# A change to a kernel

A Trainium2 kernel in Tile. Each change is traced through the code before it is run; then its result is given, and at the end why.

## The inputs

From the reference program:

~~~python
D_MODEL = 1024
BATCH = 1
SEQ = 1024
DEPTH = 1
DEC_BATCH = 8
DEC_SEQ = 4
PAST_LEN = 8192
PAGE_SIZE = 128
D_MIX = D_MODEL
D_POOL = D_MIX // 4
POOL_WINDOWS = (2, 4, 8, 16)
POOL_GROUPS = len(POOL_WINDOWS)
POOL_GC = D_POOL // POOL_GROUPS
POOL_PAST = max(POOL_WINDOWS) - 1
D_SCONV = (D_MIX - D_POOL) // 2
D_CCONV = D_MIX - D_POOL - D_SCONV
SCONV_K = 3
CCONV_K = 31
FFN_K = 3
D_FF = ((8 * D_MODEL // 3 + 127) // 128) * 128
D_IN = D_POOL + 3 * D_SCONV + 2 * D_CCONV
EPS = 1e-6
kernel_name = "hybrid_pool_shortconv_conformer_decoder_step"
_drawn_inputs = setup_inputs
def setup_inputs(seed: int = 0) -> dict:
    key = jax.random.key(seed)
    ks = iter(jax.random.split(key, 32))
    def nrm(shape, s):
        return jax.random.normal(next(ks), shape, jnp.float32) * s
    return {
        "x_prompt": nrm((BATCH, SEQ, D_MODEL), 1.0),
        "x_sample": nrm((DEC_BATCH, DEC_SEQ, D_MODEL), 1.0),
        "c_prompt": nrm((BATCH, D_MODEL), 1.0),
        "c_sample": nrm((DEC_BATCH, D_MODEL), 1.0),
        "state_pool": nrm((DEPTH, DEC_BATCH, POOL_PAST, D_POOL), 1.0),
        "state_sconv": nrm((DEPTH, DEC_BATCH, SCONV_K - 1, D_SCONV), 1.0),
        "state_cconv": nrm((DEPTH, DEC_BATCH, CCONV_K - 1, D_CCONV), 0.5),
        "state_ffn": nrm((DEPTH, DEC_BATCH, FFN_K - 1, 2 * D_FF), 1.0),
        "w_ada": nrm((DEPTH, D_MODEL, 6 * D_MODEL), 0.5 * D_MODEL ** -0.5),
        "b_ada": nrm((DEPTH, 6 * D_MODEL), 0.01),
        "g_mix_pre": 1.0 + nrm((DEPTH, D_MODEL), 0.05),
        "g_mix_post": 1.0 + nrm((DEPTH, D_MODEL), 0.05),
        "g_ffn_pre": 1.0 + nrm((DEPTH, D_MODEL), 0.05),
        "g_ffn_post": 1.0 + nrm((DEPTH, D_MODEL), 0.05),
        "w_in": nrm((DEPTH, D_MODEL, D_IN), D_MODEL ** -0.5),
        "pool_w": nrm((DEPTH, POOL_GROUPS, POOL_GC, POOL_GC), POOL_GC ** -0.5),
        "pool_scale": 1.0 + nrm((DEPTH, D_POOL), 0.1),
        "sconv_w": nrm((DEPTH, SCONV_K, D_SCONV), SCONV_K ** -0.5),
        "cconv_w": nrm((DEPTH, CCONV_K, D_CCONV), CCONV_K ** -0.5),
        "cconv_b": nrm((DEPTH, D_CCONV), 0.01),
        "cln_g": 1.0 + nrm((DEPTH, D_CCONV), 0.05),
        "cln_b": nrm((DEPTH, D_CCONV), 0.01),
        "w_out": nrm((DEPTH, D_MIX, D_MODEL), D_MIX ** -0.5),
        "w_up": nrm((DEPTH, D_MODEL, 2 * D_FF), D_MODEL ** -0.5),
        "ffn_conv_w": nrm((DEPTH, FFN_K, 2 * D_FF), FFN_K ** -0.5),
        "w_down": nrm((DEPTH, D_FF, D_MODEL), D_FF ** -0.5),
    }
def setup_inputs(seed=0):
    import zlib
    import numpy as np
    out = dict(_drawn_inputs(seed))
    spreads = {}
    factors = {'b_ada': 2.889,
     'g_mix_post': 3.58,
     'g_ffn_post': 3.922,
     'pool_scale': 3.739,
     'cconv_b': 8.0,
     'cln_g': 8.0,
     'cln_b': 60.472}
    for name, (base, spread) in spreads.items():
        noise = np.random.default_rng([zlib.crc32(name.encode()), seed]).standard_normal(out[name].shape)
        drawn = base * np.exp(spread * noise) if base else spread * noise
        out[name] = __import__('jax').numpy.asarray(drawn.astype(out[name].dtype))
    for name, factor in factors.items():
        out[name] = (out[name] * factor).astype(out[name].dtype)
    return out
~~~

## The kernel

This version passes the check below. Parts that the changes do not touch are left out, as marked.

~~~python
from contextlib import ExitStack
import numpy as np
import concourse.bass as bass
import concourse.tile as tile
from concourse import mybir
from concourse.masks import make_identity
from concourse._compat import with_exitstack
F32 = mybir.dt.float32
F32R = mybir.dt.float32r
AF = mybir.ActivationFunctionType
ALU = mybir.AluOpType
PSUM = bass.MemoryType.PSUM
P = 128
D = 1024
KT = D // P
NPR = 1024
NS, ST = 8, 4
T = NPR + NS * ST
CW = T // 3
NT = 9
FF = 2816
FT = FF // P
EPS = 1e-6
M_POOL, M_HB, M_BG, M_CG, M_AC, M_BC = 0, 2, 5, 8, 11, 14
POOL_W = (2, 4, 8, 16)
PP, SP_, CP = 15, 2, 30
# ... lines 27 to 30 left out
PAR_OFF = {}
_o = 0
for _n, _w in PAR_LAYOUT:
    PAR_OFF[_n] = (_o, _w)
    _o += _w
NPAR = _o
def tile_rows(i):
    return P if i < 8 else NS * ST
@with_exitstack
def body(ctx: ExitStack, tc: tile.TileContext, a, o):
    nc = tc.nc
    act, dve, pool, pe, sync = nc.scalar, nc.vector, nc.gpsimd, nc.tensor, nc.sync
    const = ctx.enter_context(tc.tile_pool(name="const", bufs=1))
    stream = ctx.enter_context(tc.tile_pool(name="stream", bufs=2))
    small = ctx.enter_context(tc.tile_pool(name="small", bufs=4))
    bd_cm = tc.tile_pool(name="bd", bufs=1, reuse_waits="tile")
# ... lines 47 to 49 left out
    par = const.tile([P, NPAR], F32, name="par")
    sync.dma_start(par, a["par"])
    def pr(name, i=None):
        off, w = PAR_OFF[name]
        return par[:, off:off + w] if i is None else par[:, off + i:off + i + 1]
    scT = const.tile([P, KT, 32], F32, name="scT")
    pool.memset(scT, 0.0)
    act.activation(scT[:, :, 0:9], cT, AF.Silu)
    ident = const.tile([P, P], F32, name="ident")
# ... lines 59 to 65 stand in the diff
    aT = [const.tile([P, KT, 9], F32, name=f"aT{i}") for i in range(2)]
    bT = [const.tile([P, KT, 9], F32, name=f"bT{i}") for i in range(2)]
    x1d = tc.dram_tile([T, D], F32, name="x1d")
# ... lines 69 to 74 stand in the diff
        raw = stream.tile([P, 1024], F32, name="raw")
        hi = stream.tile([P, 1024], F32R, name="whi")
        lo = stream.tile([P, 1024], F32R, name="wlo")
        if shape == 3:
            sync.dma_start(raw.rearrange("p (k m) -> p k m", m=P), src)
        else:
            sync.dma_start(raw, src)
        act.copy(hi, raw)
        dve.tensor_tensor(out=lo, in0=raw, in1=hi.bitcast(F32), op=ALU.subtract)
        if shape == 3:
            return hi.rearrange("p (k m) -> p k m", m=P), lo.rearrange("p (k m) -> p k m", m=P)
        return hi, lo
    def rstd_of(ss, rows, scale):
        ms = small.tile([P, 1], F32, name="ms")
        dve.tensor_scalar(out=ms[:rows], in0=ss[:rows], scalar1=scale, scalar2=EPS, op0=ALU.mult, op1=ALU.add)
        r = small.tile([P, 1], F32, name="rs")
        pool.tensor_tensor(out=r[:rows], in0=ms[:rows], in1=nhalf[:rows, 0:1], op=ALU.pow)
        return r
    def ada_chunk(wpool, blk, j):
# ... lines 94 to 96 left out
        ps = psb()
# ... lines 98 to 103 left out
        pt = psb()
        pe.transpose(pt[:, 0:P], ad, ident)
        pv = pt[:, 0:P].rearrange("p (g r) -> p g r", r=32)
        off = PAR_OFF[bname][0]
        bias = par[:, off + 4 * j:off + 4 * j + 4].unsqueeze(2).broadcast_to([P, 4, 9])
        goff = PAR_OFF[gname][0]
        gb = par[:, goff + 2 * j:goff + 2 * j + 2].unsqueeze(2).broadcast_to([P, 2, 9])
        dve.tensor_tensor(out=bT[blk][:, 2 * j:2 * j + 2, :], in0=pv[:, 0:2, 0:9], in1=bias[:, 0:2], op=ALU.add)
        tmp = wpool.tile([P, 2, 9], F32, name="adt")
        dve.tensor_tensor(out=tmp, in0=pv[:, 2:4, 0:9], in1=bias[:, 2:4], op=ALU.add)
        dve.scalar_tensor_tensor(out=aT[blk][:, 2 * j:2 * j + 2, :], in0=tmp, scalar=1.0, in1=gb,
                                 op0=ALU.add, op1=ALU.mult)
    hh = bd.tile([P, KT, T], F32R, name="hh")
# ... lines 117 to 172 stand in the diff
        return t.rearrange("p (c n) -> p c n", n=CW)
    def ps_parts(ps):
        return (ps[:, 0:2, 0:CW], ps[:, 2, 0:320], ps[:, 2, 320:CW].rearrange("p (s t) -> p s t", t=ST))
    def flat_parts(t):
        return (t[:, 0:704].rearrange("p (c n) -> p c n", n=CW), t[:, 704:NPR],
                t[:, NPR:T].rearrange("p (s t) -> p s t", t=ST))
    def ext_parts(e, past):
        w = past + ST
        return (e[:, past:past + 704].rearrange("p (c n) -> p c n", n=CW), e[:, past + 704:past + NPR],
                e[:, past + NPR:past + NPR + NS * w].rearrange("p (s w) -> p s w", w=w)[:, :, past:w])
    def ext_state(e, past):
        w = past + ST
        return e[:, past + NPR:past + NPR + NS * w].rearrange("p (s w) -> p s w", w=w)[:, :, 0:past]
    def ext_new(e, past):
        w = past + ST
        return e[:, NPR:NPR + 9 * w].rearrange("p (s w) -> p s w", w=w)[:, :, 0:past]
# ... lines 189 to 194 stand in the diff
            e = p1.tile([P, NPR + 9 * (CP + ST)], F32, name=f"cext{t}")
            pool.memset(e[:, 0:CP], 0.0)
            sync.dma_start(ext_state(e, CP), a["st_cc"][t])
            cext.append(e)
        sst = p1.tile([P, 3, NS, SP_], F32, name="sst")
        sync.dma_start(sst, a["st_sc"])
# ... lines 201 to 255 stand in the diff
            pool.memset(u[:, 0:PP], 0.0)
            sync.dma_start(ext_state(u, PP), a["st_p"][p])
            for d, s in zip(ext_parts(u, PP), ps_parts(ps)):
                act.copy(d, s)
# ... lines 260 to 265 stand in the diff
            allr = slice(0, 128)
            if p == 0:
                dbl(B, u, 1, 1, lo_)
                dbl(A, u, 1, 1, hi_)
                dbl(B, A, 2, 3, hi_)
                halves = ((lo_, B, 2), (hi_, B, 4))
            else:
                dbl(A, u, 1, 1, allr)
                dbl(B, A, 2, 3, allr)
                dbl(A, B, 4, 7, allr)
                dbl(B, A, 8, 15, hi_)
                halves = ((lo_, A, 8), (hi_, B, 16))
            pl = w1056()
            fo = PAR_OFF["pfix"][0] + 16 * p
            for rows, S, w in halves:
                dve.tensor_tensor(out=S[rows, PP:PP + 16], in0=S[rows, PP:PP + 16], in1=par[rows, fo:fo + 16], op=ALU.mult)
                dve.scalar_tensor_tensor(out=pl[rows, 0:NPR], in0=S[rows, PP:PP + NPR], scalar=1.0 / w,
# ... lines 283 to 313 stand in the diff
                ch = p1.tile([P, 2, 2048], F32, name="adaw")
                sync.dma_start(ch, a["adag"][c])
                for kk in range(2):
                    k = 2 * c + kk
                    for j in range(4):
                        pe.matmul(g[32 * j:32 * j + 32, :], lhsT=scT[:, k, :], rhs=ch[:, kk, 512 * j:512 * (j + 1)],
                                  start=(k == 0), stop=(k == KT - 1), tile_position=(0, 32 * j))
            gb = w1056()
# ... lines 322 to 364 stand in the diff
        Gs = wpool.tile([NS * ST, D], F32, name="Gs", bufs=1)
        sync.dma_start(G, gd[0:1, which * D:(which + 1) * D].broadcast_to([P, D]))
        sync.dma_start(Gs, gd[1:9, which * D:(which + 1) * D].unsqueeze(1).broadcast_to([NS, ST, D]))
        return G, Gs
    def y_split(wpool, src, k, g):
        hi = wpool.tile([P, 384], F32R, name="yhi", bufs=4)
        lo = wpool.tile([P, 384], F32R, name="ylo", bufs=4)
        n = 384 if g < 2 else 256
        s = src[:, k, 384 * g:384 * g + n]
# ... lines 374 to 381 left out
    def proj_k(ps, i, g, ys, wk, first, last):
        hi, lo = ys
        whi, wlo = wk
        cs = slice(P * (i - 3 * g), P * (i - 3 * g) + P)
        if i == 8:
            passes = ((hi, whi), (hi, wlo))
        else:
            passes = ((hi, whi), (lo, whi), (hi, wlo))
        for n, (s, w) in enumerate(passes):
            for c in range(2):
                pe.matmul(ps[:, c, :], lhsT=s[:, cs], rhs=w[:, 512 * c:512 * (c + 1)],
                          start=(first and n == 0), stop=(last and n == len(passes) - 1))
    def post(wpool, i, ps, G, Gs, xsrc):
        rows = tile_rows(i)
# ... lines 396 to 402 stand in the diff
            dve.tensor_tensor(out=t[0:32], in0=pf[0:32], in1=t[0:32], op=ALU.add)
            src, g = t[0:32], Gs
# ... lines 405 to 422 stand in the diff
                if k not in res:
                    hi = p2.tile([P, D], F32R, name=f"rh{k}", bufs=1)
                    lo = p2.tile([P, D], F32R, name=f"rl{k}", bufs=1)
                    raw = stream.tile([P, 1024], F32, name="raw")
                    sync.dma_start(raw, a["w_out"][k])
                    act.copy(hi, raw)
                    dve.tensor_tensor(out=lo, in0=raw, in1=hi.bitcast(F32), op=ALU.subtract)
                    res[k] = (hi, lo)
                return res[k]
# ... lines 432 to 486 stand in the diff
    with tc.tile_pool(name="p3", bufs=1, reuse_waits="tile") as p3:
        fst = p3.tile([P, 2 * FT, 9, 2], F32, name="fst")
        sync.dma_start(fst, a["st_f"])
        exts = []
        for i in range(2):
# ... lines 492 to 501 stand in the diff
            act.activation(acc[:, 0:1072], e[:, 2:1074], AF.Copy, scale=par[:, wo + 2:wo + 3])
            for k in (1, 0):
                dve.scalar_tensor_tensor(out=acc[:, 0:1072], in0=e[:, k:k + 1072], scalar=par[:, wo + k:wo + k + 1],
# ... lines 505 to 530 stand in the diff
    psB_cm.__exit__(None, None, None)
    psD = ctx.enter_context(tc.tile_pool(name="psD", bufs=4, space=PSUM, reuse_waits="tile"))
    p4 = ctx.enter_context(tc.tile_pool(name="p4", bufs=2, reuse_waits="tile"))
    G, Gs = load_gate(p4, 1)
    for g in range(3):
        tiles = (3 * g, 3 * g + 1, 3 * g + 2) if g < 2 else (8, 6, 7)
        pss = {}
        blocks = [(0, 1)] + [(k,) for k in range(2, FT - 2)] + [(FT - 2, FT - 1)]
        for blk in blocks:
            yw = [(k, y_split(p4, ff, k, g), split_stream(a["w_down"][k], 2)) for k in blk]
            for i in tiles:
                if i not in pss:
                    pss[i] = psD.tile([P, 2, 512], F32, name="psd")
                for k, ys, wk in yw:
# ... lines 545 to 551 stand in the diff
    "x": (T, D), "cT": (P, KT, 9), "par": (P, NPAR), "ada": (2, 4, P, KT, 512), "adag": (4, P, 2, 2048),
    "gateb": (P, 512), "gateg": (P, 512), "w_in": (17, P, KT, P), "w_out": (KT, P, D), "w_up": (2 * FT, P, KT, P),
    "w_down": (FT, P, D), "pw": (P, 2, P), "st_cc": (3, P, NS, CP), "st_sc": (P, 3, NS, SP_), "st_p": (2, P, NS, PP),
    "st_f": (P, 2 * FT, 9, 2),
}
OUTS = {
    "y": (T, D), "n_p": (2, P, 9, PP), "n_sc": (P, 3, 9, SP_), "n_cc": (3, P, 9, CP), "n_f": (P, 2 * FT, 9, 2),
}
# ... lines 560 to 562 left out
def lay_out(i):
# ... lines 564 to 581 left out
    par = {}
    for n, (s, q) in (("b1", (bs[0], bs[1])), ("b2", (bs[3], bs[4]))):
        par[n] = np.stack([feat(s).reshape(P, 4, 2), feat(q).reshape(P, 4, 2)], 2).reshape(P, 16)
# ... lines 585 to 599 left out
    pw = np.zeros((P, 2, P), f32)
# ... lines 601 to 627 left out
    pp, sp = state(res["out_n_p"], True, PP)
    psc, ssc = state(res["out_n_sc"], False, SP_)
    pcc, scc = state(res["out_n_cc"], True, CP)
    pf, sf = state(res["out_n_f"], False, 2)
    return (y[None, 0:NPR], y[NPR:].reshape(NS, ST, D), pp, psc, pcc, pf, sp, ssc, scc, sf)
~~~

## The check

Each version is built for the chip and then run in the instruction-level simulator with its race detector on. The run must end, and the outputs must be finite and agree with the reference within bounds. A version can fail by a data race, a semaphore race, a deadlock, NaN or inf, wrong values, a read of memory that it has not written, or a refusal by the build. The simulator fills memory that was never written with NaN and refuses most reads of bytes that still belong to an earlier tile. Tile gives a tile its slot at its first write; tiles of one tag take their slots in the order in which the code first writes them, while other ready work may be reordered; a deadlock over slots is found when the kernel is built. The race detector takes semaphore waits and drains, with what follows from them, as order. Queue order serves between TensorE's matmuls and transposes, except in the row-tile case below; on another engine it does not order a compute instruction's write after an earlier compute instruction's read, whatever the distance. It also counts as data races, when nothing orders them, two engines on one PSUM bank and 32-partition quadrant, reads included; two matmuls from different row tiles of one tiling mode into one bank and quadrant; and two Pool instructions in which different Q7 cores both read or both write the same 16 partitions, the cores being counted from each operand's start partition. A wait on an engine's compute instruction covers its earlier compute instructions. Most reads of SBUF or PSUM bytes last written under another tensor's name are refused, padding included.

## Change 1, to the kernel above

~~~diff
--- before.py
+++ after.py
@@ -59,7 +59,7 @@
     make_identity(nc, ident)
     ones = const.tile([P, P], F32, name="ones")
     dve.memset(ones, 1.0 / 384.0)
-    one1 = const.tile([1, P], F32, name="one1")
+    one1 = const.tile([P, P], F32, name="one1")
     dve.memset(one1, 1.0)
     nhalf = const.tile([P, 11], F32, name="nhalf")
     dve.memset(nhalf, -0.5)
@@ -69,6 +69,11 @@
     gd = tc.dram_tile([9, 2048], F32, name="gd")
     psB_cm = tc.tile_pool(name="psB", bufs=2, space=PSUM)
     psB = psB_cm.__enter__()
+    psA_cm = tc.tile_pool(name="psA", bufs=2, space=PSUM, reuse_waits="tile")
+    psA = psA_cm.__enter__()
+    ctx.enter_context(tc.manual_schedule(engines={mybir.EngineType.PE}))
+    def psa():
+        return psA.tile([P, 3, 512], F32, name="psa")
     def psb():
         return psB.tile([P, 512], F32, name="psb")
     def split_stream(src, shape):
@@ -117,56 +122,63 @@
     hl = bd.tile([P, KT, T], F32R, name="hl")
     ya_cm = tc.tile_pool(name="ya", bufs=1, side="right")
     ya = ya_cm.__enter__()
+    lnp_cm = tc.tile_pool(name="lnp", bufs=1, side="right")
+    lnp = lnp_cm.__enter__()
     yb = ya.tile([P, KT, T], F32, name="yb")
-    with tc.tile_pool(name="p0", bufs=2) as p0:
-        for i in range(NT):
-            rows = tile_rows(i)
-            xt = p0.tile([P, D], F32, name="xt", bufs=3)
-            sync.dma_start(xt[:rows], a["x"][i * P:i * P + rows, :])
-            junk = p0.tile([P, D], F32, name="junk", bufs=1)
-            ss = small.tile([P, 1], F32, name="ss")
-            act.activation(junk[:rows], xt[:rows], AF.Square, accum_out=ss[:rows])
-            r = rstd_of(ss, rows, 1.0 / D)
-            xn = p0.tile([P, D], F32, name="xn")
-            dve.tensor_scalar(out=xn[:rows], in0=xt[:rows], scalar1=r[:rows], scalar2=None, op0=ALU.mult)
-            for q in range(2):
-                pt = psb()
-                pv = pt.rearrange("p (k n) -> p k n", n=P)[:, :, 0:rows]
-                for kk in range(4):
-                    k = 4 * q + kk
-                    pe.transpose(pv[:, kk, :], xn[:rows, k * P:(k + 1) * P], ident[:rows, :rows])
-                dst = yb[:, 4 * q:4 * q + 4, i * P:i * P + rows]
-                if q == 0:
-                    act.copy(dst, pv)
-                else:
-                    dve.tensor_copy(dst, pv)
-        for j in range(4):
-            ada_chunk(p0, 0, j)
-            for k in (2 * j, 2 * j + 1):
-                dve.tensor_scalar(out=yb[:, k, 0:NPR], in0=yb[:, k, 0:NPR], scalar1=aT[0][:, k, 0:1],
-                                  scalar2=bT[0][:, k, 0:1], op0=ALU.mult, op1=ALU.add)
-            sv = yb[:, 2 * j:2 * j + 2, NPR:T].rearrange("p k (s t) -> p k s t", t=ST)
-            for op, m in ((ALU.mult, aT[0]), (ALU.add, bT[0])):
-                mb = m[:, 2 * j:2 * j + 2, 1:9].unsqueeze(3).broadcast_to([P, 2, NS, ST])
-                dve.tensor_tensor(out=sv, in0=sv, in1=mb, op=op)
-            for k in (2 * j, 2 * j + 1):
-                act.copy(hh[:, k, :], yb[:, k, :])
-                dve.tensor_tensor(out=hl[:, k, :], in0=yb[:, k, :], in1=hh[:, k, :].bitcast(F32), op=ALU.subtract)
-    psA_cm = tc.tile_pool(name="psA", bufs=2, space=PSUM, reuse_waits="tile")
-    psA = psA_cm.__enter__()
-    def psa():
-        return psA.tile([P, 3, 512], F32, name="psa")
-    def mm_k(ps, hi, lo, k, nk, ah, al, cs=(0, 1, 2)):
-        for n, (w, h) in enumerate(((hi, ah), (hi, al), (lo, ah))):
+    p0_cm = tc.tile_pool(name="p0", bufs=2)
+    p0 = p0_cm.__enter__()
+    for i in range(NT):
+        rows = tile_rows(i)
+        xt = p0.tile([P, D], F32, name="xt", bufs=3)
+        sync.dma_start(xt[:rows], a["x"][i * P:i * P + rows, :])
+        junk = p0.tile([P, D], F32, name="junk", bufs=1)
+        ss = small.tile([P, 1], F32, name="ss")
+        act.activation(junk[:rows], xt[:rows], AF.Square, accum_out=ss[:rows])
+        r = rstd_of(ss, rows, 1.0 / D)
+        xn = p0.tile([P, D], F32, name="xn")
+        dve.tensor_scalar(out=xn[:rows], in0=xt[:rows], scalar1=r[:rows], scalar2=None, op0=ALU.mult)
+        for q in range(2):
+            pt = psb()
+            pv = pt.rearrange("p (k n) -> p k n", n=P)[:, :, 0:rows]
+            for kk in range(4):
+                k = 4 * q + kk
+                pe.transpose(pv[:, kk, :], xn[:rows, k * P:(k + 1) * P], ident[:rows, :rows])
+            dst = yb[:, 4 * q:4 * q + 4, i * P:i * P + rows]
+            if q == 0:
+                act.copy(dst, pv)
+            else:
+                dve.tensor_copy(dst, pv)
+    def make_h(j):
+        for k in (2 * j, 2 * j + 1):
+            dve.tensor_scalar(out=yb[:, k, 0:NPR], in0=yb[:, k, 0:NPR], scalar1=aT[0][:, k, 0:1],
+                              scalar2=bT[0][:, k, 0:1], op0=ALU.mult, op1=ALU.add)
+        sv = yb[:, 2 * j:2 * j + 2, NPR:T].rearrange("p k (s t) -> p k s t", t=ST)
+        for op, m in ((ALU.mult, aT[0]), (ALU.add, bT[0])):
+            mb = m[:, 2 * j:2 * j + 2, 1:9].unsqueeze(3).broadcast_to([P, 2, NS, ST])
+            dve.tensor_tensor(out=sv, in0=sv, in1=mb, op=op)
+        for k in (2 * j, 2 * j + 1):
+            act.copy(hh[:, k, :], yb[:, k, :])
+            dve.tensor_tensor(out=hl[:, k, :], in0=yb[:, k, :], in1=hh[:, k, :].bitcast(F32), op=ALU.subtract)
+    def mm_k(ps, w, k, ah, al, cs=(0, 1, 2)):
+        hi, lo = w
+        for n, (wt, h) in enumerate(((hi, ah), (hi, al), (lo, ah))):
             for c in cs:
-                pe.matmul(ps[:, c, 0:CW], lhsT=w[:, k, :], rhs=h[:, k, c * CW:(c + 1) * CW],
-                          start=(k == 0 and n == 0), stop=(k == nk - 1 and n == 2))
-    def mm_tile(src):
-        hi, lo = split_stream(src, 3)
-        ps = psa()
-        for k in range(KT):
-            mm_k(ps, hi, lo, k, KT, hh, hl)
-        return ps
+                pe.matmul(ps[:, c, 0:CW], lhsT=wt[:, k, :], rhs=h[:, k, c * CW:(c + 1) * CW],
+                          start=(k == 0 and n == 0), stop=(k == KT - 1 and n == 2))
+    ada_chunk(p0, 0, 0)
+    make_h(0)
+    w_b, w_a = split_stream(a["w_in"][M_BC], 3), split_stream(a["w_in"][M_AC], 3)
+    ps_b, ps_a = psa(), psa()
+    for j in range(1, 4):
+        ada_chunk(p0, 0, j)
+        make_h(j)
+        for k in (2 * j - 2, 2 * j - 1):
+            mm_k(ps_b, w_b, k, hh, hl)
+            mm_k(ps_a, w_a, k, hh, hl)
+    for ps, w in ((ps_b, w_b), (ps_a, w_a)):
+        for k in (6, 7):
+            mm_k(ps, w, k, hh, hl)
+    p0_cm.__exit__(None, None, None)
     def flat(ps):
         return ps[:, :, 0:CW]
     def v3(t):
@@ -189,6 +201,43 @@
     def acc_parts(t):
         v = t[:, 1026:1026 + 48].rearrange("p (s w) -> p s w", w=6) if t.shape[1] >= 1074 else None
         return (t[:, 0:704].rearrange("p (c n) -> p c n", n=CW), t[:, 704:NPR], v[:, :, 0:ST])
+    sq_rows = lnp.tile([P, CW], F32, name="row")
+    rs_rows = lnp.tile([P, CW], F32, name="row2")
+    def ln_mean():
+        for c in range(3):
+            yv = yb[:, 5:8, c * CW:(c + 1) * CW]
+            pm = psb()
+            for j in range(3):
+                pe.matmul(pm[:, 0:CW], lhsT=ones, rhs=yv[:, j, :], start=(j == 0), stop=(j == 2))
+            dve.tensor_tensor(out=yv, in0=yv, in1=pm[:, 0:CW].unsqueeze(1).broadcast_to([P, 3, CW]), op=ALU.subtract)
+    def ln_var():
+        pv = psb()
+        for c in range(3):
+            rw = slice(32 * c, 32 * c + 1)
+            for j in range(3):
+                sq = lnp.tile([P, CW], F32, name="sq", bufs=2)
+                act.activation(sq, yb[:, 5 + j, c * CW:(c + 1) * CW], AF.Square)
+                pe.matmul(pv[rw, 0:CW], lhsT=ones[:, 0:1], rhs=sq, start=(j == 0), stop=(j == 2), tile_position=(0, 32 * c))
+        for c in range(3):
+            rw = slice(32 * c, 32 * c + 1)
+            act.copy(sq_rows[rw, :], pv[rw, 0:CW])
+            vt = small.tile([32, 11], F32, name="vt")
+            sync.dma_start(vt, sq_rows[rw, :])
+            dve.tensor_scalar(out=vt, in0=vt, scalar1=EPS, scalar2=None, op0=ALU.add)
+            rt = small.tile([32, 11], F32, name="rt")
+            pool.tensor_tensor(out=rt, in0=vt, in1=nhalf[0:32, :], op=ALU.pow)
+            sync.dma_start(rs_rows[rw, :], rt)
+    def ln_apply():
+        for c in range(3):
+            yv = yb[:, 5:8, c * CW:(c + 1) * CW]
+            rw = slice(32 * c, 32 * c + 1)
+            pr_ = psb()
+            pe.matmul(pr_[:, 0:CW], lhsT=one1[rw, :], rhs=rs_rows[rw, :], start=True, stop=True, tile_position=(32 * c, 0))
+            dve.tensor_tensor(out=yv, in0=yv, in1=pr_[:, 0:CW].unsqueeze(1).broadcast_to([P, 3, CW]), op=ALU.mult)
+            for j in range(3):
+                act.activation(yv[:, j, :], yv[:, j, :], AF.Silu, scale=pr("clg", j), bias=pr("clb", j))
+    man_cm = tc.manual_schedule(engines={mybir.EngineType.DVE, mybir.EngineType.Activation})
+    man_cm.__enter__()
     with tc.tile_pool(name="p1", bufs=1, reuse_waits="tile") as p1:
         cext = []
         for t in range(3):
@@ -201,55 +250,43 @@
         pw = p1.tile([P, 2, P], F32, name="pw")
         sync.dma_start(pw, a["pw"])
         nsc = p1.tile([P, 3, 9, SP_], F32, name="nsc")
+        cscr = p1.tile([P, 992], F32, name="cscr")
         def w1056():
             return p1.tile([P, T], F32, name="w1056", bufs=3)
         def glu(t, ps_b, ps_a):
             sg = w1056()
             act.activation(v3(sg), flat(ps_b), AF.Sigmoid)
+            yield
             for d, s, g in zip(ext_parts(cext[t], CP), ps_parts(ps_a), flat_parts(sg)):
                 dve.tensor_tensor(out=d, in0=s, in1=g, op=ALU.mult)
+            y, off = yb[:, 5 + t, :], PAR_OFF["cw"][0] + 31 * t
+            act.activation(y[:, 0:NPR], cext[t][:, 0:NPR], AF.Identity, scale=par[:, off:off + 1], bias=pr("cb", t))
             sync.dma_start(o["n_cc"][t], ext_new(cext[t], CP))
+            yield
         def conv31(t):
             e, y = cext[t], yb[:, 5 + t, :]
             off = PAR_OFF["cw"][0] + 31 * t
-            act.activation(y[:, 0:NPR], e[:, 0:NPR], AF.Identity, scale=par[:, off:off + 1], bias=pr("cb", t))
+            ev = e[:, CP + NPR:CP + NPR + NS * 34].rearrange("p (s w) -> p s w", w=34)
+            scr = cscr[:, 0:992].rearrange("p (s t k) -> p s t k", t=ST, k=31)
+            wb = par[:, off:off + 31].unsqueeze(1).broadcast_to([P, NS, 31])
+            for u in range(ST):
+                dve.tensor_tensor(out=scr[:, :, u, :], in0=ev[:, :, u:u + 31], in1=wb, op=ALU.mult)
+            yield
+            ys = y[:, NPR:T]
+            dve.tensor_reduce(out=ys.rearrange("p (s t) -> p s t", t=ST), in_=scr, op=ALU.add, axis=mybir.AxisListType.X)
+            dve.tensor_scalar(out=ys, in0=ys, scalar1=pr("cb", t), scalar2=None, op0=ALU.add)
+            yield
             for k in range(1, 31):
                 dve.scalar_tensor_tensor(out=y[:, 0:NPR], in0=e[:, k:k + NPR], scalar=par[:, off + k:off + k + 1],
                                          in1=y[:, 0:NPR], op0=ALU.mult, op1=ALU.add)
-            ev = e[:, CP + NPR:CP + NPR + NS * 34].rearrange("p (s w) -> p s w", w=34)
-            scr = w1056()[:, 0:992].rearrange("p (s t k) -> p s t k", t=ST, k=31)
-            wb = par[:, off:off + 31].unsqueeze(1).broadcast_to([P, NS, 31])
-            for u in range(ST):
-                dve.tensor_tensor(out=scr[:, :, u, :], in0=ev[:, :, u:u + 31], in1=wb, op=ALU.mult)
-            ys = y[:, NPR:T]
-            dve.tensor_reduce(out=ys.rearrange("p (s t) -> p s t", t=ST), in_=scr, op=ALU.add, axis=mybir.AxisListType.X)
-            dve.tensor_scalar(out=ys, in0=ys, scalar1=pr("cb", t), scalar2=None, op0=ALU.add)
-        def layernorm():
-            for c in range(3):
-                yv = yb[:, 5:8, c * CW:(c + 1) * CW]
-                pm = psb()
-                for j in range(3):
-                    pe.matmul(pm[:, 0:CW], lhsT=ones, rhs=yv[:, j, :], start=(j == 0), stop=(j == 2))
-                dve.tensor_tensor(out=yv, in0=yv, in1=pm[:, 0:CW].unsqueeze(1).broadcast_to([P, 3, CW]), op=ALU.subtract)
-                sq = v3(w1056())
-                act.activation(sq, yv, AF.Square)
-                pvv = psb()
-                for j in range(3):
-                    pe.matmul(pvv[0:1, 0:CW], lhsT=ones[:, 0:1], rhs=sq[:, j, :], start=(j == 0), stop=(j == 2))
-                row = p1.tile([1, CW], F32, name="row", bufs=2)
-                act.copy(row, pvv[0:1, 0:CW])
-                vt = small.tile([32, 11], F32, name="vt")
-                sync.dma_start(vt, row)
-                dve.tensor_scalar(out=vt, in0=vt, scalar1=EPS, scalar2=None, op0=ALU.add)
-                rt = small.tile([32, 11], F32, name="rt")
-                pool.tensor_tensor(out=rt, in0=vt, in1=nhalf[0:32, :], op=ALU.pow)
-                row2 = p1.tile([1, CW], F32, name="row2", bufs=2)
-                sync.dma_start(row2, rt)
-                pr_ = psb()
-                pe.matmul(pr_[:, 0:CW], lhsT=one1, rhs=row2, start=True, stop=True)
-                dve.tensor_tensor(out=yv, in0=yv, in1=pr_[:, 0:CW].unsqueeze(1).broadcast_to([P, 3, CW]), op=ALU.mult)
-                for j in range(3):
-                    act.activation(yv[:, j, :], yv[:, j, :], AF.Silu, scale=pr("clg", j), bias=pr("clb", j))
+                yield
+        convs = []
+        def fill(n):
+            while n > 0 and convs:
+                if next(convs[0], 0) == 0:
+                    convs.pop(0)
+                else:
+                    n -= 1
         def pool_tile(p, ps):
             L = PP + NPR + NS * (PP + ST)
             u = p1.tile([P, L + ST], F32, name="pu")
@@ -260,6 +297,7 @@
             sync.dma_start(o["n_p"][p], ext_new(u, PP))
             A = p1.tile([P, L], F32, name="pA")
             B = p1.tile([P, L], F32, name="pB")
+            fill(1)
             def dbl(dst, src, s, f, rows):
                 dve.tensor_tensor(out=dst[rows, f:L], in0=src[rows, f:L], in1=src[rows, f - s:L - s], op=ALU.add)
             lo_, hi_ = slice(0, 64), slice(64, 128)
@@ -283,31 +321,12 @@
                                          in1=u[rows, PP:PP + NPR], op0=ALU.mult, op1=ALU.subtract)
                 dve.scalar_tensor_tensor(out=flat_parts(pl)[2][rows], in0=ext_parts(S, PP)[2][rows], scalar=1.0 / w,
                                          in1=ext_parts(u, PP)[2][rows], op0=ALU.mult, op1=ALU.subtract)
-            for c in range(3):
-                pp = psb()
-                pe.matmul(pp[:, 0:CW], lhsT=pw[:, p, :], rhs=pl[:, c * CW:(c + 1) * CW], start=True, stop=True)
-                act.activation(yb[:, p, c * CW:(c + 1) * CW], pp[:, 0:CW], AF.Copy, scale=pr("psc", p))
-        def conv3(e, w_off, acc):
-            act.activation(acc[:, 0:1072], e[:, 2:1074], AF.Copy, scale=par[:, w_off + 2:w_off + 3])
-            for k in (1, 0):
-                dve.scalar_tensor_tensor(out=acc[:, 0:1072], in0=e[:, k:k + 1072], scalar=par[:, w_off + k:w_off + k + 1],
-                                         in1=acc[:, 0:1072], op0=ALU.mult, op1=ALU.add)
-        def sconv(t, ps_h, get_cg, get_bg):
-            hb = w1056()
-            act.copy(v3(hb), flat(ps_h))
-            z = p1.tile([P, 1078], F32, name="zext", bufs=2)
-            pool.memset(z[:, 0:2], 0.0)
-            act.copy(ext_state(z, SP_), sst[:, t])
-            ps_c = get_cg()
-            for d, s, g in zip(ext_parts(z, SP_), ps_parts(ps_c), flat_parts(hb)):
-                dve.tensor_tensor(out=d, in0=s, in1=g, op=ALU.mult)
-            acc = p1.tile([P, 1074], F32, name="sacc")
-            conv3(z, PAR_OFF["sw"][0] + 3 * t, acc)
-            dve.tensor_copy(nsc[:, t], ext_new(z, SP_))
-            ps_b = get_bg()
-            for d, s, g in zip(flat_parts(yb[:, 2 + t, :]), ps_parts(ps_b), acc_parts(acc)):
-                dve.tensor_tensor(out=d, in0=s, in1=g, op=ALU.mult)
-        gps = None
+            def project():
+                for c in range(3):
+                    pp = psb()
+                    pe.matmul(pp[:, 0:CW], lhsT=pw[:, p, :], rhs=pl[:, c * CW:(c + 1) * CW], start=True, stop=True)
+                    act.activation(yb[:, p, c * CW:(c + 1) * CW], pp[:, 0:CW], AF.Copy, scale=pr("psc", p))
+            return project
         def gates():
             g = psb()
             for c in range(4):
@@ -322,43 +341,125 @@
             gg = w1056()
             sync.dma_start(gb[:, 0:512], a["gateb"])
             sync.dma_start(gg[:, 0:512], a["gateg"])
-            dve.tensor_tensor(out=gb[:, 0:512], in0=g, in1=gb[:, 0:512], op=ALU.add)
-            dve.tensor_tensor(out=gb[:, 0:512], in0=gb[:, 0:512], in1=gg[:, 0:512], op=ALU.mult)
-            for j in range(4):
-                sync.dma_start(gd[:, 512 * j:512 * (j + 1)], gb[32 * j:32 * j + 9, 0:512])
-        def w_in(m):
-            return mm_tile(a["w_in"][m])
-        (bh, bl), (ah_, al_) = split_stream(a["w_in"][M_BC], 3), split_stream(a["w_in"][M_AC], 3)
-        ps_b, ps_a = psa(), psa()
-        for k in range(6):
-            mm_k(ps_b, bh, bl, k, KT, hh, hl)
-            mm_k(ps_a, ah_, al_, k, KT, hh, hl)
-        for k in (6, 7):
-            mm_k(ps_b, bh, bl, k, KT, hh, hl)
-        for k in (6, 7):
-            mm_k(ps_a, ah_, al_, k, KT, hh, hl)
-        BG = -100000
-        glu(0, ps_b, ps_a)
-        with tc.high_priority(offset=BG):
-            conv31(0)
-        for t in (1, 2):
-            ps_b = w_in(M_BC + t)
-            ps_a = w_in(M_AC + t)
-            glu(t, ps_b, ps_a)
-            with tc.high_priority(offset=BG):
-                conv31(t)
-        with tc.high_priority(offset=BG):
-            layernorm()
+            def out():
+                dve.tensor_tensor(out=gb[:, 0:512], in0=g, in1=gb[:, 0:512], op=ALU.add)
+                dve.tensor_tensor(out=gb[:, 0:512], in0=gb[:, 0:512], in1=gg[:, 0:512], op=ALU.mult)
+                for j in range(4):
+                    sync.dma_start(gd[:, 512 * j:512 * (j + 1)], gb[32 * j:32 * j + 9, 0:512])
+            return out
+        seq = [M_BC + 1, M_AC + 1, M_BC + 2, M_AC + 2, M_POOL, M_POOL + 1]
+        for t in range(3):
+            seq += [M_HB + t, M_CG + t, M_BG + t]
+        ws, pss = {}, {"a": ps_a, "b": ps_b}
+        def prep(n):
+            if n < len(seq):
+                ws[n] = split_stream(a["w_in"][seq[n]], 3)
+        def mm(n):
+            pss[n] = psa()
+            for k in range(KT):
+                mm_k(pss[n], ws[n], k, hh, hl)
+        sc = {}
+        def hb(t, ps):
+            b = w1056()
+            act.copy(v3(b), flat(ps))
+            z = p1.tile([P, 1078], F32, name="zext")
+            pool.memset(z[:, 0:2], 0.0)
+            act.copy(ext_state(z, SP_), sst[:, t])
+            sc[t] = (b, z)
+        def cg(t, ps):
+            b, z = sc[t]
+            for d, s, g in zip(ext_parts(z, SP_), ps_parts(ps), flat_parts(b)):
+                dve.tensor_tensor(out=d, in0=s, in1=g, op=ALU.mult)
+            acc = p1.tile([P, 1074], F32, name="sacc")
+            wo = PAR_OFF["sw"][0] + 3 * t
+            act.activation(acc[:, 0:1072], z[:, 2:1074], AF.Copy, scale=par[:, wo + 2:wo + 3])
+            fill(2)
+            for k in (1, 0):
+                dve.scalar_tensor_tensor(out=acc[:, 0:1072], in0=z[:, k:k + 1072], scalar=par[:, wo + k:wo + k + 1],
+                                         in1=acc[:, 0:1072], op0=ALU.mult, op1=ALU.add)
+            dve.tensor_copy(nsc[:, t], ext_new(z, SP_))
+            sc[t] = acc
+        def bg(t, ps):
+            for d, s, g in zip(flat_parts(yb[:, 2 + t, :]), ps_parts(ps), acc_parts(sc[t])):
+                dve.tensor_tensor(out=d, in0=s, in1=g, op=ALU.mult)
+        prep(0)
+        g0 = glu(0, ps_b, ps_a)
+        next(g0)
+        prep(1)
+        mm(0)
+        next(g0)
+        convs.append(conv31(0))
+        fill(4)
+        mm(1)
         ada_chunk(p1, 1, 0)
+        g1 = glu(1, pss[0], pss[1])
+        next(g1)
+        prep(2)
+        fill(9)
+        mm(2)
+        next(g1)
+        convs.append(conv31(1))
+        prep(3)
+        fill(7)
+        mm(3)
         ada_chunk(p1, 1, 1)
-        pool_tile(0, w_in(M_POOL))
+        g2 = glu(2, pss[2], pss[3])
+        next(g2)
+        prep(4)
+        fill(9)
+        mm(4)
+        next(g2)
+        convs.append(conv31(2))
+        prep(5)
+        fill(6)
+        mm(5)
         ada_chunk(p1, 1, 2)
+        pj0 = pool_tile(0, pss[4])
+        prep(6)
+        fill(4)
+        mm(6)
         ada_chunk(p1, 1, 3)
-        pool_tile(1, w_in(M_POOL + 1))
-        gates()
-        for t in range(3):
-            sconv(t, w_in(M_HB + t), lambda: w_in(M_CG + t), lambda: w_in(M_BG + t))
+        pj1 = pool_tile(1, pss[5])
+        prep(7)
+        fill(1)
+        pj0()
+        mm(7)
+        hb(0, pss[6])
+        prep(8)
+        pj1()
+        g_out = gates()
+        fill(13)
+        mm(8)
+        cg(0, pss[7])
+        prep(9)
+        fill(3)
+        mm(9)
+        bg(0, pss[8])
+        g_out()
+        prep(10)
+        fill(5)
+        mm(10)
+        hb(1, pss[9])
+        prep(11)
+        fill(8)
+        mm(11)
+        cg(1, pss[10])
+        prep(12)
+        fill(3)
+        mm(12)
+        bg(1, pss[11])
+        prep(13)
+        fill(6)
+        mm(13)
+        hb(2, pss[12])
+        prep(14)
+        fill(8)
+        mm(14)
+        cg(2, pss[13])
+        fill(999)
+        bg(2, pss[14])
         sync.dma_start(o["n_sc"], nsc)
+    man_cm.__exit__(None, None, None)
     psA_cm.__exit__(None, None, None)
     def load_gate(wpool, which):
         G = wpool.tile([P, D], F32, name="G", bufs=1)
@@ -396,7 +497,6 @@
         pf = ps.rearrange("p c n -> p (c n)")
         xt = wpool.tile([P, D], F32, name="px")
         sync.dma_start(xt[:rows], xsrc[i * P:i * P + rows, :])
-        junk = wpool.tile([P, D], F32, name="pj", bufs=1)
         t = wpool.tile([P, D], F32, name="pt")
         if i == 8:
             act.copy(t[0:32], pf[32:64])
@@ -405,18 +505,18 @@
         else:
             src, g = pf, G
         ss = small.tile([P, 1], F32, name="ss")
-        act.activation(junk[:rows], src, AF.Square, accum_out=ss[:rows])
+        act.activation(pf[:rows] if i == 8 else t, src, AF.Square, accum_out=ss[:rows])
         r = rstd_of(ss, rows, 1.0 / D)
         dve.scalar_tensor_tensor(out=t[:rows], in0=src, scalar=r[:rows], in1=g[:rows], op0=ALU.mult, op1=ALU.mult)
         dve.tensor_tensor(out=t[:rows], in0=t[:rows], in1=xt[:rows], op=ALU.add)
-        return xt, junk, t
+        return xt, t
     psC_cm = tc.tile_pool(name="psC", bufs=3, space=PSUM, reuse_waits="tile")
     psC = psC_cm.__enter__()
     hh2 = bd.tile([P, KT, T], F32R, name="hh")
     hl2 = bd.tile([P, KT, T], F32R, name="hl")
     with tc.tile_pool(name="p2", bufs=2, reuse_waits="tile") as p2:
         G, Gs = load_gate(p2, 0)
-        RES = (1, 0, 4, 3)
+        RES = (5, 6, 7)
         res = {}
         def w_get(k):
             if k in RES:
@@ -432,55 +532,90 @@
             return split_stream(a["w_out"][k], 2)
         def finish(i, ps):
             rows = tile_rows(i)
-            xt, junk, t = post(p2, i, ps, G, Gs, a["x"])
+            xt, t = post(p2, i, ps, G, Gs, a["x"])
             sync.dma_start(x1d[i * P:i * P + rows, :], t[:rows])
             ss = small.tile([P, 1], F32, name="ss")
-            act.activation(junk[:rows], t[:rows], AF.Square, accum_out=ss[:rows])
+            act.activation(xt[:rows], t[:rows], AF.Square, accum_out=ss[:rows])
             r = rstd_of(ss, rows, 1.0 / D)
             dve.tensor_scalar(out=xt[:rows], in0=t[:rows], scalar1=r[:rows], scalar2=None, op0=ALU.mult)
-            h2 = p2.tile([P, KT, P], F32, name="h2f", bufs=1)
-            for q in range(2):
-                pt = psb()
-                pv = pt.rearrange("p (k n) -> p k n", n=P)[:, :, 0:rows]
-                for kk in range(4):
-                    k = 4 * q + kk
-                    pe.transpose(pv[:, kk, :], xt[:rows, k * P:(k + 1) * P], ident[:rows, :rows])
-                if i < 8:
+            def back():
+                h2 = p2.tile([P, KT, P], F32, name="h2f", bufs=1)
+                for q in range(2):
+                    pt = psb()
+                    pv = pt.rearrange("p (k n) -> p k n", n=P)[:, :, 0:rows]
                     for kk in range(4):
                         k = 4 * q + kk
-                        sa, sb = aT[1][:, k, 0:1], bT[1][:, k, 0:1]
-                        if kk % 2 == 0:
-                            dve.tensor_scalar(out=h2[:, k, :], in0=pv[:, kk, :], scalar1=sa, scalar2=sb,
-                                              op0=ALU.mult, op1=ALU.add)
-                        else:
-                            act.activation(h2[:, k, :], pv[:, kk, :], AF.Identity, scale=sa, bias=sb)
-                else:
-                    hv = h2[:, 4 * q:4 * q + 4, 0:32].rearrange("p k (s t) -> p k s t", t=ST)
-                    sv = pv.rearrange("p k (s t) -> p k s t", t=ST)
-                    ma = aT[1][:, 4 * q:4 * q + 4, 1:9].unsqueeze(3).broadcast_to([P, 4, NS, ST])
-                    mb = bT[1][:, 4 * q:4 * q + 4, 1:9].unsqueeze(3).broadcast_to([P, 4, NS, ST])
-                    dve.tensor_tensor(out=hv, in0=sv, in1=ma, op=ALU.mult)
-                    dve.tensor_tensor(out=hv, in0=hv, in1=mb, op=ALU.add)
-            dh = hh2[:, :, i * P:i * P + rows]
-            act.copy(dh, h2[:, :, 0:rows])
-            dve.tensor_tensor(out=hl2[:, :, i * P:i * P + rows], in0=h2[:, :, 0:rows], in1=dh.bitcast(F32),
-                              op=ALU.subtract)
-        orders = ([0, 1, 2, 5, 6, 7, 4, 3], [0, 1, 2, 5, 6, 7, 4, 3], [0, 1, 2, 5, 6, 7, 4, 3])
+                        pe.transpose(pv[:, kk, :], xt[:rows, k * P:(k + 1) * P], ident[:rows, :rows])
+                    if i < 8:
+                        for kk in range(4):
+                            k = 4 * q + kk
+                            sa, sb = aT[1][:, k, 0:1], bT[1][:, k, 0:1]
+                            if kk % 2 == 0:
+                                dve.tensor_scalar(out=h2[:, k, :], in0=pv[:, kk, :], scalar1=sa, scalar2=sb,
+                                                  op0=ALU.mult, op1=ALU.add)
+                            else:
+                                act.activation(h2[:, k, :], pv[:, kk, :], AF.Identity, scale=sa, bias=sb)
+                    else:
+                        hv = h2[:, 4 * q:4 * q + 4, 0:32].rearrange("p k (s t) -> p k s t", t=ST)
+                        sv = pv.rearrange("p k (s t) -> p k s t", t=ST)
+                        ma = aT[1][:, 4 * q:4 * q + 4, 1:9].unsqueeze(3).broadcast_to([P, 4, NS, ST])
+                        mb = bT[1][:, 4 * q:4 * q + 4, 1:9].unsqueeze(3).broadcast_to([P, 4, NS, ST])
+                        dve.tensor_tensor(out=hv, in0=sv, in1=ma, op=ALU.mult)
+                        dve.tensor_tensor(out=hv, in0=hv, in1=mb, op=ALU.add)
+                dh = hh2[:, :, i * P:i * P + rows]
+                act.copy(dh, h2[:, :, 0:rows])
+                dve.tensor_tensor(out=hl2[:, :, i * P:i * P + rows], in0=h2[:, :, 0:rows], in1=dh.bitcast(F32),
+                                  op=ALU.subtract)
+            return back
+        def mm_up(ps, w, k, cs, sub=None):
+            hi, lo = w
+            for n, (wt, h) in enumerate(((hi, hh2), (hi, hl2), (lo, hh2))):
+                for c in cs:
+                    pe.matmul(ps[:, c if sub is None else sub, 0:CW], lhsT=wt[:, k, :], rhs=h[:, k, c * CW:(c + 1) * CW],
+                              start=(k == 0 and n == 0), stop=(k == KT - 1 and n == 2))
+        backs = []
         for g in range(3):
             tiles = (3 * g, 3 * g + 1, 3 * g + 2) if g < 2 else (8, 6, 7)
-            od = orders[g]
-            pss = {i: psC.tile([P, 2, 512], F32, name="psc") for i in tiles}
-            for blk in ((od[0:2], od[2:3], od[3:4], od[4:5], od[5:6], od[6:8])):
+            if g == 0:
+                blocks = ((0,), (1,), (2,), (3,), (4,), (5,), (6, 7))
+            else:
+                blocks = ((5, 0), (1,), (2,), (3,), (4,), (6, 7))
+            pss, nxt = {}, []
+            for bi, blk in enumerate(blocks):
                 yw = [(k, y_split(p2, yb, k, g), w_get(k)) for k in blk]
                 for i in tiles:
+                    if bi == 0:
+                        pss[i] = psC.tile([P, 2, 512], F32, name="psc")
                     for k, ys, wk in yw:
-                        proj_k(pss[i], i, g, ys, wk, k == od[0], k == od[-1])
-                    if blk[-1] == od[-1]:
-                        finish(i, pss[i])
-    psC_cm.__exit__(None, None, None)
+                        proj_k(pss[i], i, g, ys, wk, k == blocks[0][0], k == blocks[-1][-1])
+                    if bi == 0 and backs:
+                        backs.pop(0)()
+                    if bi == len(blocks) - 1:
+                        nxt.append(finish(i, pss[i]))
+                if g == 0 and bi == 0:
+                    ln_mean()
+                if g == 0 and bi == 1:
+                    ln_var()
+                if g == 0 and bi == 4:
+                    ln_apply()
+            backs = nxt
+        ws = [split_stream(a["w_up"][m], 3) for m in (0, FT)]
+        up0 = []
+        for w in ws:
+            ps = psC.tile([P, 2, 512], F32, name="psc")
+            for k in range(KT):
+                mm_up(ps, w, k, (0, 1))
+                if k in (3, 7) and backs:
+                    backs.pop(0)()
+            up0.append(ps)
+        up0c = []
+        for w in ws:
+            ps = psb()
+            for k in range(KT):
+                mm_up(ps.unsqueeze(1), w, k, (2,), 0)
+            up0c.append(ps)
+    lnp_cm.__exit__(None, None, None)
     ya_cm.__exit__(None, None, None)
-    psA_cm = tc.tile_pool(name="psA2", bufs=2, space=PSUM, reuse_waits="tile")
-    psA = psA_cm.__enter__()
     fe_cm = tc.tile_pool(name="fe", bufs=1, side="right", reuse_waits="tile")
     fe = fe_cm.__enter__()
     ff = fe.tile([P, FT, T], F32, name="ff")
@@ -492,10 +627,10 @@
             e = p3.tile([P, 1078], F32, name=f"fext{i}")
             pool.memset(e[:, 0:2], 0.0)
             exts.append(e)
-        def up_half(m, ps):
+        def up_half(m, ps, parts=None):
             e = exts[0 if m < FT else 1]
             dve.tensor_copy(ext_state(e, 2), fst[:, m, 1:9, :])
-            for d, s in zip(ext_parts(e, 2), ps_parts(ps)):
+            for d, s in zip(ext_parts(e, 2), parts or ps_parts(ps)):
                 act.copy(d, s)
             acc = p3.tile([P, 1074], F32, name="facc", bufs=2)
             wo = PAR_OFF["fw"][0] + 3 * m
@@ -505,26 +640,28 @@
                                          in1=acc[:, 0:1072], op0=ALU.mult, op1=ALU.add)
             dve.tensor_copy(fst[:, m], ext_new(e, 2))
             return acc
-        ws = [split_stream(a["w_up"][m], 3) for m in (0, FT)]
-        pss = [psa(), psa()]
-        for w, ps in zip(ws, pss):
+        def up_mm(m):
+            w = split_stream(a["w_up"][m], 3)
+            ps = psA.tile([P, 3, 512], F32, name="psa")
             for k in range(KT):
-                mm_k(ps, w[0], w[1], k, KT, hh2, hl2, (0, 1))
-        for w, ps in zip(ws, pss):
-            for k in range(KT):
-                mm_k(ps, w[0], w[1], k, KT, hh2, hl2, (2,))
-        def up_mm(m):
-            hi, lo = split_stream(a["w_up"][m], 3)
-            ps = psa()
-            for k in range(KT):
-                mm_k(ps, hi, lo, k, KT, hh2, hl2)
+                mm_k(ps, w, k, hh2, hl2)
             return ps
-        for i in range(FT):
-            ga = up_half(i, pss[0] if i == 0 else up_mm(i))
-            act.activation(ga[:, 0:1072], ga[:, 0:1072], AF.Silu)
-            va = up_half(i + FT, pss[1] if i == 0 else up_mm(i + FT))
+        def parts0(n):
+            c = up0c[n]
+            return (up0[n][:, :, 0:CW], c[:, 0:320], c[:, 320:CW].rearrange("p (s t) -> p s t", t=ST))
+        def gated(i, ga, va):
             dve.tensor_tensor(out=ff[:, i, 0:NPR], in0=ga[:, 0:NPR], in1=va[:, 0:NPR], op=ALU.mult)
             dve.tensor_tensor(out=flat_parts(ff[:, i, :])[2], in0=acc_parts(ga)[2], in1=acc_parts(va)[2], op=ALU.mult)
+        ga = up_half(0, None, parts0(0))
+        act.activation(ga[:, 0:1072], ga[:, 0:1072], AF.Silu)
+        gated(0, ga, up_half(FT, None, parts0(1)))
+        psC_cm.__exit__(None, None, None)
+        psA_cm = tc.tile_pool(name="psA2", bufs=2, space=PSUM, reuse_waits="tile")
+        psA = psA_cm.__enter__()
+        for i in range(1, FT):
+            ga = up_half(i, up_mm(i))
+            act.activation(ga[:, 0:1072], ga[:, 0:1072], AF.Silu)
+            gated(i, ga, up_half(i + FT, up_mm(i + FT)))
         sync.dma_start(o["n_f"], fst)
     psA_cm.__exit__(None, None, None)
     bd_cm.__exit__(None, None, None)
@@ -545,7 +682,7 @@
                     proj_k(pss[i], i, g, ys, wk, k == 0, k == FT - 1)
                 if blk[-1] == FT - 1:
                     rows = tile_rows(i)
-                    xt, junk, t = post(p4, i, pss[i], G, Gs, x1d)
+                    xt, t = post(p4, i, pss[i], G, Gs, x1d)
                     sync.dma_start(o["y"][i * P:i * P + rows, :], t[:rows])
     fe_cm.__exit__(None, None, None)
 INS = {
~~~

### Trace

1. The hunks, in order.
 - `one1` grows from [1,128] to [128,128].
 - `psA` (2 x 3 banks) opens beside `psB` (2 x 1 bank), and PE goes under `manual_schedule`.
 - Pool `lnp` opens on the right. The p0 work is split into `make_h` and `ada_chunk`, with `mm_k` for `ps_b`/`ps_a` woven in.
 - `ln_mean`, `ln_var` and `ln_apply` replace `layernorm`, using tags `row`, `row2` and `sq`.
 - DVE and ACT are manual across p1. `glu` and `conv31` become generators, `fill` drains the `conv31` ones, `cscr` is new, and `zext` drops to one buffer.
 - `gates` and `pool_tile` return closures, and `prep`/`mm` run over `seq`.
 - `post` loses `junk`, and its Square writes `t` or `pf`.
 - p2 has `RES` = (5,6,7), deferred `back`, and `up0`/`up0c` in `psC`/`psB`.
 - p3 takes `parts0`, and `psA2` opens later.

2. Banks. psB 2 + psA 6 = 8. After psA exits, psB 2 + psC 6 = 8. `psC_cm.__exit__` precedes `psA2`, so that phase holds 2 + 6, and psD's 8 come after psB exits. All fit.

3. SBUF. `lnp` adds 1408 + 1408 + 2 x 1408 = 5632 bytes. p1 loses 4 x 1408 for the old rows and 4312 for one `zext`, and gains 3968 for `cscr`: 5976 fewer, so p1's phase shrinks by 344. p2 loses one resident pair (8192) and `pj` (4096), more than `lnp` adds. `one1` already reserved 512 bytes per partition. p0's printed tiles are about 24 KiB, and p1's cext and w1056 alone exceed that.

4. Woven accumulation. j=1 feeds k=0,1; j=2 feeds 2,3; j=3 feeds 4,5; the tail feeds 6,7. `start` falls at k=0, n=0 and `stop` at k=7, n=2. Each k was made by `make_h(j-1)` before its matmul in PE order. Both groups own separate banks, so neither start clears the other's bits.

5. Can manual order deadlock over psa? Slots alternate. `mm(0)` takes ps_b's slot, whose only reader, the Sigmoid, is in the first `next(g0)`. `mm(1)` takes ps_a's, read in the second `next(g0)`. In the middle, `mm(6)` follows `pool_tile(0, pss[4])`, and `mm(7)` follows `pool_tile(1, pss[5])`. At the end, `mm(14)` follows `hb(2, pss[12])`. Every release stands earlier in code, so no cycle forms.

6. Stream has two buffers. `prep(2)` follows `mm(1)`, and its slot's readers are `mm(0)`. `prep(1)` needs w_a, whose matmuls end before p1. `prep(14)` follows `mm(13)`. Every `prep(n)` stands after `mm(n-2)` and before `mm(n)`.

7. w1056 has three buffers. First writes run sg0, sg1, sg2, pl0, pl1, b0, gb, gg, b1, b2. b0 takes sg2's slot, already read. gb and gg need pl0 and pl1, and both `pj0()` and `pj1()` precede `gates()`. b1 follows `cg(0)`, which reads b0, and `g_out()` precedes b2. `zext` and `sacc` at one buffer: `hb(1)` follows `cg(0)`, and `cg(1)` follows `bg(0)`. In psB, `g` stays open until `g_out()`, with no other psb user between.

8. Does every convolution finish? `next(convs[0], 0) == 0` is false for a yielded None and true on exhaustion. Each `conv31` yields 1 + 1 + 30 = 32 times, and `fill(999)` covers any remainder of 96. `glu` is advanced twice, and everything in it stands before the second yield. `y[:, 0:NPR]` is seeded there by ACT before the DVE taps; `ys` comes from the reduce over `cscr`, which its four multiplies filled (992 = 8 x 4 x 31).

9. LN statistics. In `ln_var`, row c goes to partition 32c with `tile_position=(0, 32 * c)`: three column tiles of one row tile in one bank, each in its own quadrant. The Trainium skill's page on PSUM says first_mm clears only the quadrants written, so no partial sum is lost. ACT copies only partitions 0, 32 and 64 into `sq_rows`; the DMAs read those rows and write the same rows of `rs_rows`. Both operands of the pow start at partition 0. Nothing reads the unwritten rows.

10. Do `ln_apply`'s row tiles (0,0), (32,0), (64,0) collide in a bank? With two psb buffers, c=0 and c=1 take different banks. c=2 reuses c=0's, but only after the DVE multiply that reads it, which waited for matmul 0. The chain orders them. `one1` is memset on all 128 partitions, so the weights at 32 and 64 exist.

11. Is LN complete in time? It starts after `fill(999)`. In g=0, `ln_apply` runs after k=4, and `y_split` of k=5 comes next. Groups 1 and 2 start with k=5 and stop at 7, and the blocks name each k once.

12. Does deferred `back` deadlock on `px`, two buffers with three finishes? The third `px` DMA waits for `back` 0's transposes. PE order is last-block matmuls, then next group tile 0, then `back` 0. Tile 0's matmul needs only the first psC slot, released by the Square and the scaled multiply of finish 0. The third psC tile's readers also need no `px`: the add of `xt` comes after. So `back` 0 runs, frees a slot, and finish 2 proceeds. `pt` slots free without `back`, and sync is not manual. In g=2 the same release comes at k=3 of the first up weight.

13. Are hh2 columns ready? Chunks 0 and 1 read columns 0:704; tiles 0..5 have their `back` by g=2's block 0. Tiles 8, 6, 7 are popped at three of the four k in (3,7) points, before the chunk-2 matmuls read 704:1056. `up0` takes two psC slots, released by finish(8) and finish(6); `up0c` takes both psb buffers, with no later psb user. `parts0` shapes are [128,2,352], [128,320] and [128,8,4], matching `ext_parts`.

14. `post`. For i=8 the Square reads `t[0:32]` and writes `pf[0:32]`, fp32 in PSUM, legal for ACT, after DVE's read of it. Otherwise it fills `t`, which the DVE multiply overwrites. `xt` receives Square junk after its last read, then the normalised row.

15. Right-side lifetime: `lnp` closes before `ya`, and `fe` reuses that space with tile waits. Inner lines of `ada_chunk` are left out; its printed transposes and adds follow code order.

16. No fault was met. The riskiest new access is the third `px` write against deferred transposes under a manual PE; `backs.pop(0)()` right after the first tile's matmuls closes it. The row-tiled broadcast is next, closed by the DVE read between users of a bank. The forecast is a pass, with residual doubt over builder handling of the mixed manual order.

Verdict before the run: it passes the check (chance of passing: 82 in 100).

### Result

The version passed the check.

## Why change 1 passed

A near version deadlocked:

~~~text
DeadlockException: Deadlock detected!
Tile zext_1969 (needed by I-1970, InstMemset from kernel.py::366) is waiting for a slot of tag 'zext' (without tag= or offset=, a tile's tag is its name) of pool 'p1' (bufs=1); all of that tag's slots are held by zext_1675.
Tile w1056_1673 (needed by I-1674, InstTensorCopy from kernel.py::364) is waiting for a slot of tag 'w1056' (without tag= or offset=, a tile's tag is its name) of pool 'p1' (bufs=3); all of that tag's slots are held by w1056_1532, w1056_1669, w1056_1670.
[cut]
~~~

From that version to this one:

~~~diff
--- before.py
+++ after.py
@@ -425,9 +425,9 @@
         pj0()
         mm(7)
-        g_out = gates()
         hb(0, pss[6])
         prep(8)
+        pj1()
+        g_out = gates()
         fill(13)
-        pj1()
         mm(8)
         cg(0, pss[7])
~~~

The near version broke over the order of `hb`, `pj1` and `gates` on the three `w1056` buffers, with ACT, DVE and PE all in code order. In the near version `g_out = gates()` stood before `hb(0, pss[6])`, and `pj1()` after `fill(13)`. In that order the three tiles first written before `b0` are pool tile 1's `pl`, `gb` and `gg`, which fits w1056_1532, w1056_1669 and w1056_1670: the next `w1056` then belongs to `act.copy(v3(b), flat(ps))`, the InstTensorCopy named.

`gb` and `gg` stay held until `g_out()`, after `bg(0, ...)`. `pl` is freed by `pj1()`'s three matmuls. Gate tile `g` holds one psB buffer, so each `pp` of `pj1()` after the first needs the other one emptied by an ACT copy, and in ACT order that copy stands behind the blocked `hb(0)` copy. `zext_1969` is a follow-on: `hb(1)` waits for `hb(0)`'s `z`, which `cg(0)` never reads.

Here the order is `hb(0)`, `pj1()`, `gates()`. `b0` takes the slot of `sg2`, already read; `pj1()` has both psB buffers and no blocked ACT instruction ahead of it; `gb` and `gg` then follow `pl0` and `pl1`. The rule comes from the code's manual schedule and the message.

On a chip. No chip run of this version is shown, and a pass in the simulator leaves that open.

The trace in hindsight. The forecast was right. Step 7 decided it: its first-write order "sg0, sg1, sg2, pl0, pl1, b0, gb, gg, b1, b2" is correct, and it names `pj0()` and `pj1()` before `gates()`, the order the near version broke. It left out why `pj1()` needs a free ACT. Step 16 ranked the `px` chain as riskiest; the near run shows that the `w1056` order could deadlock, and no run shown here breaks the `px` chain. Recounted: 32 yields and 96 in all hold; with each slot padded to 32 bytes, 5976 and 344 become 5984 and 352. Step 15 rested on left-out lines of `ada_chunk`. The pass settles the doubt over mixed manual order for the build and the simulator only.

To carry over. When a change puts engines in code order, list each tag's first writes in that order and check for each that the instructions freeing the slot it takes, with the PSUM evacuations they need, do not stand behind that writer on its engine.
